# A change to a kernel

A Trainium2 kernel in Tile. Each change is traced through the code before it is run; then its result is given, and at the end why.

## The inputs

From the reference program:

~~~python
D_MODEL = 1024
BATCH = 1
SEQ = 1024
DEPTH = 1
GRID_W = 64
CTX_LEN = 256
NA_HEADS = 8
NA_HEAD_DIM = 64
NA_WIN_H = 8
NA_WIN_W = 16
RET_HEADS = 4
RET_QK_DIM = 128
RET_V_DIM = 256
RET_CHUNK = 128
D_FF = int(math.ceil(8 * D_MODEL / 3 / 128)) * 128
CONV_W = 3
ROPE_BASE = 10000.0
EPS = 1e-6
NA_W = NA_HEADS * NA_HEAD_DIM
RET_QK_W = RET_HEADS * RET_QK_DIM
RET_V_W = RET_HEADS * RET_V_DIM
IN_SPLITS = [NA_W, NA_W, NA_W, RET_QK_W, RET_QK_W, RET_V_W, RET_V_W, D_MODEL, D_MODEL]
IN_COLS = sum(IN_SPLITS)
IN_OFFSETS = [int(o) for o in np.cumsum(IN_SPLITS)[:-1]]
kernel_name = "hybrid_natten_retention_convffn_dit"
_drawn_inputs = setup_inputs
def setup_inputs(seed: int = 0) -> dict:
    key = jax.random.key(seed)
    ks = jax.random.split(key, 20)
    def nrm(k, shape, s):
        return jax.random.normal(k, shape, jnp.float32) * s
    base_decay = jnp.asarray(np.log(1.0 - 2.0 ** (-5.0 - np.arange(RET_HEADS))), jnp.float32)
    return {
        "x": nrm(ks[0], (BATCH, SEQ, D_MODEL), 1.0),
        "c": nrm(ks[1], (BATCH, D_MODEL), 1.0),
        "ctx": nrm(ks[2], (BATCH, CTX_LEN, D_MODEL), 1.0),
        "c_ctx": nrm(ks[3], (D_MODEL,), 1.0),
        "w_ada": nrm(ks[4], (DEPTH, D_MODEL, 6 * D_MODEL), 0.5 * D_MODEL ** -0.5),
        "b_ada": nrm(ks[5], (DEPTH, 6 * D_MODEL), 0.01),
        "norm1_g": 1.0 + nrm(ks[6], (DEPTH, D_MODEL), 0.01),
        "w_in": nrm(ks[7], (DEPTH, D_MODEL, IN_COLS), D_MODEL ** -0.5),
        "na_rpb": nrm(ks[8], (DEPTH, NA_HEADS, 2 * NA_WIN_H - 1, 2 * NA_WIN_W - 1), 0.1),
        "ret_log_decay_fwd": base_decay[None] * (1.0 + nrm(ks[9], (DEPTH, RET_HEADS), 0.05)),
        "ret_log_decay_bwd": base_decay[None] * (1.0 + nrm(ks[10], (DEPTH, RET_HEADS), 0.05)),
        "w_proj_na": nrm(ks[11], (DEPTH, NA_W, D_MODEL), NA_W ** -0.5),
        "w_proj_ret": nrm(ks[12], (DEPTH, RET_V_W, D_MODEL), RET_V_W ** -0.5),
        "w_out": nrm(ks[13], (DEPTH, D_MODEL, D_MODEL), D_MODEL ** -0.5),
        "norm2_g": 1.0 + nrm(ks[14], (DEPTH, D_MODEL), 0.01),
        "w_up": nrm(ks[15], (DEPTH, D_MODEL, 2 * D_FF), D_MODEL ** -0.5),
        "conv_w": nrm(ks[16], (DEPTH, CONV_W, 2 * D_FF), CONV_W ** -0.5),
        "conv_b": nrm(ks[17], (DEPTH, 2 * D_FF), 0.01),
        "w_down": nrm(ks[18], (DEPTH, D_FF, D_MODEL), D_FF ** -0.5),
        "final_norm_g": 1.0 + nrm(ks[19], (D_MODEL,), 0.01),
    }
def setup_inputs(seed=0):
    import zlib
    import numpy as np
    out = dict(_drawn_inputs(seed))
    spreads = {}
    factors = {'b_ada': 5.403,
     'norm1_g': 8.0,
     'na_rpb': 8.0,
     'norm2_g': 8.0,
     'conv_b': 8.0,
     'final_norm_g': 5.673}
    for name, (base, spread) in spreads.items():
        noise = np.random.default_rng([zlib.crc32(name.encode()), seed]).standard_normal(out[name].shape)
        drawn = base * np.exp(spread * noise) if base else spread * noise
        out[name] = __import__('jax').numpy.asarray(drawn.astype(out[name].dtype))
    for name, factor in factors.items():
        out[name] = (out[name] * factor).astype(out[name].dtype)
    return out
~~~

## The kernel

This version passes the check below. Parts that the changes do not touch are left out, as marked.

~~~python
from contextlib import nullcontext
import concourse.bass as bass
import concourse.tile as tile
from concourse import mybir
from concourse._compat import with_exitstack
from concourse.masks import make_identity
F32 = mybir.dt.float32
F32R = mybir.dt.float32r
AF = mybir.ActivationFunctionType
ALU = mybir.AluOpType
AX = mybir.AxisListType
PSUM = bass.MemoryType.PSUM
DRAM = bass.MemoryType.DRAM
P = 128
D = 1024
KB = D // P
T = 1024
# ... lines 18 to 35 left out
def tile_hybrid_layer(ctx, tc: tile.TileContext, io, dbg=None):
    nc = tc.nc
    vec, act, pool, pe, sync = nc.vector, nc.scalar, nc.gpsimd, nc.tensor, nc.sync
    def sb(name, side, bufs=1):
        return tc.alloc_tile_pool(name=name, bufs=bufs, side=side, reuse_waits="tile")
    def ps(name, side, bufs=1):
        return tc.alloc_tile_pool(name=name, bufs=bufs, side=side, space=PSUM, reuse_waits="tile")
    dram = tc.alloc_tile_pool(name="dram", bufs=1, space=DRAM)
# ... lines 44 to 52 left out
    d_gate = dram.tile([2 * KB, 2, P, 512], F32, name="d_gate")
    d_pn = dram.tile([KB, 2, P, 512], F32, name="d_pn")
# ... lines 55 to 76 left out
    wpool = sb("wstream", "left")
    def split(hi, lo, src, lo_eng=None):
        act.copy(hi, src)
        (lo_eng or vec).tensor_tensor(lo, src, hi.bitcast(F32), ALU.subtract)
    def rawload(src, pin=lambda ins: ins):
        raw = wpool.tile([P, 512], F32, tag="raw", bufs=3, name="raw")
        pin(sync.dma_start(raw, src))
        return raw
    def wtile():
        return wpool.tile([P, 2, 512], F32R, tag="wc", bufs=6, name="wc")
    def wload(src, lo_eng=None, into=None):
        raw = rawload(src)
        wc = into if into is not None else wtile()
        split(wc[:, 0], wc[:, 1], raw, lo_eng)
        return wc
# ... lines 92 to 104 left out
        for _ in chain(out, wcs, hi, lo):
# ... lines 106 to 112 left out
    hxpool = sb("hx", "left")
    hcpool = sb("hc", "right")
    hx = [{}, {}]
# ... lines 116 to 130 left out
    def s_tile(tag, bufs, n=D):
# ... lines 132 to 143 left out
    def low(grid, half, kb, dt):
        p, n = (hxpool, 512) if grid else (hcpool, C)
        return p.tile([P, n], dt, tag=f"low{half}{kb}", name="low")
    for kb in (*range(KB // 2, KB), *range(KB // 2)):
        for half in range(2):
            hx[0][kb, half] = hxpool.tile([P, 512], F32R, tag=f"high{half}{kb}", name="hx0")
            xT[True, kb, half] = low(True, half, kb, F32)
    for kb in range(KB):
# ... lines 152 to 158 left out
        for _ in range(n):
            pe.transpose(to, ident, ident)
    def transp(tb, kbs, tags=None, idle=0):
        grid, half, i = tb < NTB, tb // 4 % 2 if tb < NTB else 0, tb % 4 if tb < NTB else tb - NTB
        for n, kb in enumerate(kbs):
# ... lines 164 to 169 left out
    copy = {"act": act.copy, "vec": vec.tensor_copy}
# ... lines 171 to 177 left out
        return x if (grid, half, kb) in moved else tps[grid, half, kb][:, : x.shape[-1]]
# ... lines 179 to 182 left out
        act.activation(h, turned(grid, half, kb), AF.Identity, bias=sh, scale=a)
    def mod_v(grid, half, kb, v=None):
# ... lines 185 to 190 left out
        (hx if grid else hc)[1][kb, half] = lo
# ... lines 192 to 208 left out
    def load_ag(g, q):
        ag[g, q] = s_tile("x", 19)
        sync.dma_start(ag[g, q], io["w_ada1g"][sum(QS[:g]) + q])
# ... lines 212 to 223 left out
    def ag_ev(g, eng):
        arow_s[g] = s0.tile([P, 256], F32, tag="arow", bufs=1, name="arow")
        copy[eng](arow_s[g], arow[g][:, 0:256])
# ... lines 227 to 237 left out
        for kb in GROUPS[g]:
# ... lines 239 to 241 left out
    first = [[wtile() for _ in range(2)] for _ in range(3)]
    cx, ca = {}, {}
    fraw = {}
    def load_f(half, t):
        fraw[half, t] = s_tile("fr", 6, 512)
        sync.dma_start(fraw[half, t], io["w_qkv"][0, t, half])
    def split_hi(half, t):
        act.copy(first[t][half][:, 0], fraw[half, t])
    def split_lo(half, t):
        vec.tensor_tensor(first[t][half][:, 1], fraw[half, t], first[t][half][:, 0].bitcast(F32), ALU.subtract)
    def first_mm(half, kb):
        xh, xl = hxs(0, half)(kb), hxs(1, half)(kb)
        if kb == 0:
            ch[half] = [p_tile(f"c{half}") for _ in range(3)]
# ... lines 256 to 264 left out
    def mm_tile():
        return pmm.tile([P, 512], F32, tag="mm", bufs=2, name="mm")
    gate_list = [(db, br) for db in range(KB) for br in range(2)]
    spilled = {}
    fill = []
    def gate_load():
        g = gate_list[len(fill)]
        fill.append(g)
        return g, [wload(io["w_gate"][g[0], g[1], i]) for i in range(2)]
    def gate_fill(p, tag, bufs, g, wg):
        db, br = g
        for half in range(2):
            m = mm_tile()
            yield from chain(m, wg, hxs(0, half), hxs(1, half), STEP)
            t = p.tile([P, 512], F32, tag=tag, bufs=bufs, name="gs")
            act.copy(t, m)
            act.dma_start(d_gate[db * 2 + br, half], t)
            if half:
                spilled[g] = True
# ... lines 284 to 292 left out
    def load_block(pr, t):
        return [wload(io["w_qkv"][pr, t, i]) for i in range(2)]
# ... lines 295 to 301 left out
    class Pair:
        def __init__(self, pr):
            self.pr = pr
            self.qS = [na.tile([P, T], F32R, tag=f"qS{h}", bufs=2, name=f"qS{h}") for h in range(2)]
            self.kH = [na.tile([P, NK], F32R, tag=f"kH{h}", bufs=2, name=f"kH{h}") for h in range(2)]
            self.kL = kls[pr % 2]
            self.vT = na.tile([P, NK], F32, tag="vT", bufs=1, name="vT")
            self.moved = [0, 0]
        def evac_hi(self, t, half, h, m):
# ... lines 311 to 313 left out
            elif t == 2:
                act.copy(self.vT[:, T:NK] if half == 2 else local(self.vT, half), m[:, :C] if half == 2 else flat8(m))
            elif half < 2:
                act.copy(local(self.kH[h][a], half), flat8(m[a]))
# ... lines 318 to 320 left out
            else:
                act.copy(self.kH[h][a, T:NK], m[a, :C])
# ... lines 323 to 325 left out
        def evac_lo(self, t, half, h, m):
# ... lines 327 to 330 left out
            elif half < 2:
# ... lines 332 to 339 left out
        def proj(self, blocks, t, half):
            m = mm_tile()
# ... lines 342 to 347 left out
        def values(self):
            self.V = na.tile([P, NJ + NCB, 2, 2, HD], F32R, tag="V", bufs=1, name="V")
            for g0, n in ((0, 4), (4, 4), (8, 2)):
# ... lines 351 to 354 left out
                act.copy(hi, tp[:, :n])
                vec.tensor_tensor(self.V[:, g0 : g0 + n, :, 1, :], tp[:, :n], hi.bitcast(F32), ALU.subtract)
        def load_bias(self):
            self.bias = []
            for h in range(2):
                t = na.tile([P, 896], F32, tag="bias", bufs=2, name="bias")
                sync.dma_start(t, io["na_bias"][self.pr * 2 + h])
                self.bias.append(t)
    class Unit:
# ... lines 364 to 370 left out
        def scores(self):
            j, nl, nt, k0, pair = self.j, self.nl, self.nt, self.g0 * P, self.pair
            boff = 0 if j == 0 else (640 if j == NJ - 1 else 256)
            sl = [pna.tile([P, 512], F32, tag="sl", bufs=2, name="sl") for _ in range(2)]
            sc = pna.tile([P, 2, 512], F32, tag="sc", bufs=1, name="sc")[:, :, :C]
            self.st = st = na.tile([P, 16], F32, tag="st", bufs=3, name="st")
            self.Pm = Pm = [na.tile([P, 640], F32, tag="P", bufs=2, name="P") for _ in range(2)]
# ... lines 378 to 393 left out
            vec.reciprocal(rcol[:, pair.pr, :, j], st[:, 12:14])
        def transp(self, part):
            if part == 0:
                self.PT = [na.tile([P, 5, 2, P], F32R, tag="PT", bufs=2, name="PT") for _ in range(2)]
                for h in range(2):
# ... lines 399 to 402 left out
                    act.copy(PT[:, 0:4, 0], tp)
                    vec.tensor_tensor(PT[:, 0:4, 1], tp, PT[:, 0:4, 0].bitcast(F32), ALU.subtract)
            elif self.nch == 5:
# ... lines 406 to 408 left out
                for h in range(2):
                    PT = self.PT[h]
                    act.copy(PT[:, 4, 0], tp[:, h])
                    vec.tensor_tensor(PT[:, 4, 1], tp[:, h], PT[:, 4, 0].bitcast(F32), ALU.subtract)
        def values(self):
# ... lines 414 to 419 left out
            act.copy(rs, R[:, :, P : 2 * P])
            vec.tensor_tensor(rs, R[:, :, 0:P], rs, ALU.add)
        def output(self):
            pr, cs = self.pair.pr, slice(self.j * P, (self.j + 1) * P)
            o = d_ona[pr].rearrange("(h d) q -> d h q", h=2)[:, :, cs]
            if pr * NJ + self.j < NPAIR * NJ - 1:
# ... lines 426 to 429 left out
    def ada_load():
        w = na.tile([P, D], F32, tag="aw", bufs=2, name="aw")
        sync.dma_start(w, io["w_ada2"][len(ada2)])
# ... lines 433 to 437 left out
        late(vec.scalar_tensor_tensor(w, w, 1.0, cs2, ALU.mult, ALU.mult, accum_out=col[:, 16 + i : 17 + i]))
        if i + 2 < 32:
            ada_load()
    KH = KB // 2
# ... lines 442 to 460 left out
    def gate_jobs():
        return weight_jobs(d_g, [io["w_rg"][h] for h in range(RH)] + [io["w_gate"][db] for db in range((NA_FILL + RET_FILL) // 2, KB)])
    def pret_jobs():
        return weight_jobs(d_p, [io["w_pret"].rearrange("(b n) i p x -> n b i p x", b=2)[n] for n in range(KH)])
    def up_jobs():
        return weight_jobs(d_s, [io["w_up"][seq[n]] for n in range(PRE)])
    def down_jobs(j0, j1):
        for j in range(j0, j1):
            b = {(r, c): io["w_down"][c, NH * r + j] for r in range(2) for c in range(2)}
            yield [d_w[j, c] for c in range(4)], b[0, 0], b[0, 1], b[1, 1], b[1, 0]
    def puts(it, src, n):
        late(pool.tensor_copy(tick, src))
        for _ in range(n):
# ... lines 474 to 476 left out
    def load_ex():
        cst["lg"] = const("lg", [P, 2, RH])
        sync.dma_start(ex, io["expo"])
# ... lines 480 to 497 left out
    def next_load(i):
        nraw[i] = rawload(io["w_qkv"][1, 0, i])
    def next_hi(i):
        nxt[i] = place if i else wtile()
        act.copy(nxt[i][:, 0], nraw[i])
    def next_lo(i):
        vec.tensor_tensor(nxt[i][:, 1], nraw[i], nxt[i][:, 0].bitcast(F32), ALU.subtract)
    def next_mm(half, part):
        if part == 0:
            m = mt[1, 0, half] = mm_tile()
# ... lines 508 to 517 left out
    with tc.manual_schedule():
# ... lines 519 to 819 left out
        for shape, dt, tag, bufs in (
            ([P, 896], F32, "bias", 2),
            ([P, 16], F32, "st", 3),
            ([P, 640], F32, "P", 2),
            ([P, NJ + NCB, 2, 2, HD], F32R, "V", 1),
            ([P, 5, 2, P], F32R, "PT", 2),
# ... lines 826 to 880 left out
    def prefetch(pr, t):
        if pr < NPAIR:
            blocks[pr, t] = load_block(pr, t)
        elif len(fill) < NA_FILL:
            gates.append(gate_load())
    def filler():
        for pr in range(1, NPAIR):
            if pr > 1:
                pairs.append(Pair(pr))
            for t in range(3):
                for half in (0, 1, 2) if t else (0, 1) if pr > 1 else ():
                    yield from pairs[pr].proj({t: blocks[pr, t]}, t, half)
                prefetch(pr + 1, t)
        while gates:
            g = gates.pop(0)
# ... lines 896 to 917 left out
        live = i < NPAIR * NJ
# ... lines 919 to 949 left out
    for it in (pieces, hx_sum):
        for _ in it:
# ... lines 952 to 955 left out
    act.copy(rrow[: 2 * NPAIR * NJ, 0], rt_ps[: 2 * NPAIR * NJ, :P])
# ... lines 957 to 964 left out
    sync.dma_start(cosT, io["rope"])
    Dm = rc.tile([P, RH, P], F32, name="Dm")
    def decay_masks():
        dtab = rt.tile([P, 4, P], F32, tag="nrm", bufs=2, name="dtab")
        sync.dma_start(dtab, io["dtab"])
# ... lines 970 to 977 left out
    class Head:
        def __init__(self, h):
# ... lines 980 to 986 left out
            self.wr = {}
            for kb in (4, 5, 0, 1, 6, 7, 2, 3) if h > 1 else self.kbs:
                t = rt.tile([P, 2, 512], F32R, tag="wx", bufs=6, name="wx") if kb >= (KH if h else 6) else None
                self.wr[kb] = wload(io["w_ret"][h, kb], into=t)
# ... lines 991 to 997 left out
        def front(self, i):
            src, tb = (hcp, i) if i < NCB else (hxp, self.order[i - NCB])
            c0 = P if i < NCB else 0
            m = mm_tile()
            for n, kb in enumerate(self.kbs):
                xh, xl = src(0, kb, tb * P, P), src(1, kb, tb * P, P)
                w = self.wr[kb]
# ... lines 1005 to 1009 left out
            act.copy(v[:, 0], m[:, 256:512])
# ... lines 1011 to 1013 left out
            if i < NCB:
                act.copy(r0f[:, 1], m[:, P : 2 * P])
# ... lines 1016 to 1025 left out
        def turn(self, i):
# ... lines 1027 to 1033 left out
            act.copy(qkt[:, 0], tp)
            vec.tensor_tensor(qkt[:, 1], tp, qkt[:, 0].bitcast(F32), ALU.subtract)
        def state(self, i):
# ... lines 1037 to 1039 left out
            need = {NCB: (self.ci,), NCB + NTB - 1: (self.oi,)}.get(i, (0, 1))
# ... lines 1041 to 1061 left out
            if n > 0:
                d = rt.tile([P, DV], F32, tag=f"ds{tb}", bufs=1, name="ds")
                act.copy(d, dS[:, self.oi])
                self.dss[tb] = d
        def mix_a(self, n):
# ... lines 1067 to 1070 left out
            for i, s in ((self.ci, self.sts[tb]), (self.oi, run)):
                act.copy(SS[:, 0, i], s)
# ... lines 1073 to 1083 left out
            split(A[:, 0], A[:, 1], A0[:, 0])
# ... lines 1085 to 1102 left out
        def mix_c(self, n):
# ... lines 1104 to 1109 left out
            act.copy(ot, tp)
# ... lines 1111 to 1125 left out
    def shares():
        for half in range(2):
            for pr in range(NPAIR):
                o, r = (rt.tile([P, 512], F32, tag="nrm", bufs=2, name=n) for n in ("osum", "rrep"))
                part = lambda t: t.rearrange("p (j x) -> p j x", j=NJ)
                late(sync.dma_start(part(o), local(d_ona[pr], half)))
                for h in range(2):
                    late(sync.dma_start(r[h * HD : h * HD + HD], d_r[half, pr, h : h + 1].to_broadcast([HD, 512])))
# ... lines 1134 to 1136 left out
                late(act.copy(hi, perm(o, 8)))
                late(vec.tensor_tensor(lo, perm(o, 8), hi.bitcast(F32), ALU.subtract))
                yield
                for w, t in enumerate((hi, lo)):
                    late(act.dma_start(d_on[w, half, pr].rearrange("p (r j c) -> p r j c", j=NJ, c=8), t.bitcast(F32)))
                yield
    def slot(main, mix, head=None, i=None):
# ... lines 1144 to 1155 left out
        for _ in main:
# ... lines 1157 to 1179 left out
    def tail():
        for _ in range(RET_FILL):
# ... lines 1182 to 1185 left out
    def pieces_of(it, n):
        for _ in range(n):
# ... lines 1188 to 1193 left out
    wpn = {db: [wload(io["w_pna"][db, 0])] for db in (*range(KH, KB), 0, 1)}
    for it in (tl, gate_sums, pret_sums):
        for _ in it:
# ... lines 1197 to 1207 left out
    KH = KB // 2
    def g_ps(name):
        return pg.tile([P, 512], F32, tag="g", bufs=6, name=name)
# ... lines 1211 to 1214 left out
    def hx_sums(k):
        b = {}
        for i, half in ((0, 1), (0, 0), (1, 1), (1, 0)):
# ... lines 1218 to 1225 left out
        for c, src in (("T2", b22), ("T1", b11), ("T3", b12), ("T4", b21)):
            late(act.copy(hxT[c][0][:, k], src))
            late(vec.tensor_tensor(hxT[c][1][:, k], src, hxT[c][0][:, k].bitcast(F32), ALU.subtract))
        yield
    for half in range(2):
        for pr in range(NPAIR):
            for w in range(2):
                sync.dma_start(ona[half][w][:, pr].bitcast(F32), d_on[w, half, pr])
    def open3(out, ah, al, bh, bl, first, last):
        for n, (a, b) in enumerate(((ah, bh), (ah, bl), (al, bh))):
            pe.matmul(out, a, b, start=first and n == 0, stop=last and n == 2, skip_group_check=True)
    class Seven:
        loaded = False
        def load(self):
            self.loaded = True
            self.a21, self.a22, self.a11, self.a12 = [self.raw(self.src[b, i]) for b, i in ((1, 0), (1, 1), (0, 0), (0, 1))]
            self.s1, self.s2, self.s3, self.s4 = (self.raw(None) for _ in range(4))
# ... lines 1243 to 1248 left out
        def weights(self, a):
            w = wtile()
            split(w[:, 0], w[:, 1], a)
            return w
        def prod(self, bank, a, c, first, last):
            w = a if a.shape[1] == 2 else self.weights(a)
            for k, (xh, xl) in enumerate(self.moving(c)):
                open3(bank, w[:, 0, k * P : (k + 1) * P], w[:, 1, k * P : (k + 1) * P], xh, xl, first and k == 0, last and k == KH - 1)
# ... lines 1257 to 1259 left out
        def step(self, n):
            if n == 0:
# ... lines 1262 to 1264 left out
                self.p1, self.u2, self.u3 = (self.tmp() for _ in range(3))
                self.prod(self.X, self.a11, "B11", True, False)
                act.copy(self.p1, self.X)
            elif n == 1:
                self.prod(self.Y, self.s2, "T2", True, False)
                vec.tensor_tensor(self.u2, self.p1, self.Y, ALU.subtract)
            elif n == 2:
                self.prod(self.Z, self.s1, "T1", True, False)
            elif n == 3:
                self.fetch(1, 1)
                self.prod(self.Y, self.s3, "T3", False, False)
                vec.tensor_tensor(self.u3, self.Y, self.p1, ALU.subtract)
                self.add(1, 1, self.u3, self.Z, ALU.subtract)
            elif n == 4:
# ... lines 1279 to 1281 left out
            elif n == 5:
                self.fetch(1, 0)
                self.prod(self.Y, self.a22, "T4", False, True)
                self.add(1, 0, self.Y, self.p1, ALU.subtract)
            else:
                self.fetch(0, 1)
                self.prod(self.Z, self.s4, "B22", False, True)
                self.add(0, 1, self.Z, self.u2, ALU.add)
    HALVES = {"B11": (0, 0), "B21": (KH, 0), "B22": (KH, 1)}
    def interleaved(n0, n):
        return [(i, k) for _, i, k in sorted((7 * i + 2 * k, i, k) for i in range(n0, n) for k in range(7))]
    rows = {}
    class Gates(Seven):
        def __init__(self, kind, n):
            self.kind, self.n = kind, n
            w = io["w_rg" if kind == "ret" else "w_gate"]
            self.src = {(b, i): w[n, b, i] for b in range(2) for i in range(2)}
            self.c = {}
        def load(self):
            n = self.n + (0 if self.kind == "ret" else RH - nsp)
            self.loaded = True
            self.a11, self.s2, self.s1, self.s3, self.a12, self.a22, self.s4 = map(self.raw, (self.src[0, 0], d_g[n, 1], d_g[n, 0], d_g[n, 2], self.src[0, 1], self.src[1, 1], d_g[n, 3]))
        def raw(self, src):
            t = g_raw("wr")
# ... lines 1306 to 1310 left out
        def banks(self):
            self.X, self.Y, self.Z = (g_ps("u") for _ in range(3))
# ... lines 1313 to 1322 left out
        def fetch(self, b, half):
            if self.kind == "ret" or b == 0:
                self.o = gr.tile([P, 512], F32, tag="o", bufs=2, name="o")
                sync.dma_start(self.o, d_oret[2 * self.n + b, :, half * 512 : half * 512 + 512] if self.kind == "ret" else d_pn[self.n, half])
        def done(self, b, half, t=None, src=None):
            t = self.c[b, half]
            src, n, cs = t if src is None else src, self.n, slice(half * 512, half * 512 + 512)
            act.activation(t, src, AF.Silu if self.kind == "ret" else AF.Sigmoid)
            if self.kind == "ret":
                self.rows(b, half, t)
            elif b == 0:
                vec.tensor_tensor(t, t, self.o, ALU.mult)
                pool.dma_start(d_pn[n, half], t)
            else:
                act.dma_start(d_gate[2 * n + 1, half], t)
        def rows(self, b, half, t):
            i, k = self.n // 2, 2 * (self.n % 2) + b
            rows[i, half, k] = r = row_tile("low", k) if half and not i else t
# ... lines 1341 to 1344 left out
            if i == 0 and both:
                rows["T1", k] = t1 = row_tile("high", k)
# ... lines 1347 to 1356 left out
    def row_tile(which, k):
        return hxpool.tile([P, 512], F32, tag=f"{which}1{k}", bufs=1, name="row")
    nsp = len(spilled) // 2
    gu = [Gates("ret", h) for h in range(RH)] + [Gates("merge", db) for db in range(nsp, KB)]
    hs = None
    a2 = cpool.tile([P, KB], F32, name="a2")
    def second_cols():
# ... lines 1364 to 1366 left out
        tpa = g_ps("tpa")
        pe.transpose(tpa[:32, :P], col[:, 16:48], ident)
        arow = ap_.tile([32, P], F32, name="arow")
        act.copy(arow, tpa[:32, :P])
        sync.dma_start(d_ada, arow)
    hs = [hx_sums(k) for k in range(KH)]
    order = [(db, half) for d0 in (KH, 0) for half in range(2) for db in range(d0, d0 + 4)]
    sgt, stores = {}, []
    def sg_load(n):
        db, half = order[n]
        if (db, 0) in spilled:
            sgt[n] = onap.tile([P, 512], F32, tag="pn", bufs=5, name="sgt")
            late(sync.dma_start(sgt[n], d_gate[2 * db, half]))
    for n, (db, half) in enumerate(order):
        if n in (5, 6):
            k = len(wpn) - KH
            raw, wc = rawload(io["w_pna"][k, 0], late), wtile()
            late(act.copy(wc[:, 0], raw))
            late(vec.tensor_tensor(wc[:, 1], raw, wc[:, 0].bitcast(F32), ALU.subtract))
            wpn[k] = [wc]
        for k, at in enumerate(((0, 1, 2), (0, 3, 4), (3, 7, 8), (5, 9, 10))):
            for _ in range(at.count(n)):
# ... lines 1389 to 1391 left out
        m = g_ps("pn")
        mm_a(m, wpn[db], lambda k: ona[half][0][:, k], lambda k: ona[half][1][:, k])
        if n in sgt:
            t = sgt[n]
            late(act.activation(t, t, AF.Sigmoid))
            late(vec.tensor_tensor(t, m, t, ALU.mult))
        else:
            t = onap.tile([P, 512], F32, tag="pn", bufs=5, name="pnt")
            late(act.copy(t, m))
        if n == 8:
            second_cols()
        if stores:
            late(sync.dma_start(*stores.pop()))
        stores.append((d_pn[db, half], t))
    late(sync.dma_start(*stores.pop()))
    gu[0].load()
    ap_.release()
    onap.release()
    gr = sb("gates", "right")
    PRET = (("A11", "B11"), ("S2", "T2"), ("A12", "B21"), ("S3", "T3"), ("A22", "T4"), ("S1", "T1"), ("S4", "B22"))
    xraw, xop, wraw, wop_ = {}, {}, {}, {}
    def x_load(p, k, tile):
        c = PRET[p][1]
        if c == "T2":
            xraw[p, k] = rows["T1", k]
        elif c == "T3":
            xraw[p, k] = rows[0, 1, k]
        else:
            xraw[p, k] = t = tile()
# ... lines 1421 to 1427 stand in the diff
        a = PRET[p][0]
        if a[0] == "A":
# ... lines 1430 to 1436 stand in the diff
    steps = interleaved(0, len(gu))
    last = len(gu) - 1
    marks = {steps.index((last, k)): k for k in range(7)}
    for n, (i, k) in enumerate(steps):
        gu[i].step(k)
        if k in (1, 2, 3):
            puts(up_sums, (gu[i].u3 if k == 3 else gu[i].u2)[:, 0:1], 1)
        if n in marks:
            m = marks[n]
            if m < 4:
                x_load(0, m, lambda: g_raw("xr"))
            if 0 < m < 5:
                x_split(0, m - 1)
            if m in (4, 5):
                w_load(0, m - 4)
            if m > 4:
                w_split(0, m - 5)
            if m == 6:
                for c in range(KH):
                    x_load(1, c, None)
                    x_split(1, c)
    gr.release()
    tg.release()
    rr.release()
    onp.release()
    gpool = [sb(f"gates{i}", "right") for i in range(2)]
# ... lines 1463 to 1542 stand in the diff
    h2p = sb("h2", "left")
    h2 = [[h2p.tile([P, 2, 512], F32R, tag="h2", bufs=KB, name="h2a") for _ in range(KB)], None]
# ... lines 1545 to 1553 stand in the diff
        xr = op.tile([P, D], F32, tag="xn", bufs=2, name="xn")
        sync.dma_start(x1, io["x"][tb * P : (tb + 1) * P])
        for dh in range(2):
            cs = slice(dh * 512, dh * 512 + 512)
            m = po.tile([P, 512], F32, tag="o", bufs=2, name="om")
            for kb in range(KB):
                wc = wo[kb, dh]
                h_, l_ = mg[kb, half]
                mm3(m, h_[:, ts], l_[:, ts], wc[:, 0], wc[:, 1], kb == 0, kb == KB - 1)
            vec.tensor_tensor(xr[:, cs], m, gate1[:, cs], ALU.mult)
            vec.tensor_tensor(x1[:, cs], xr[:, cs], x1[:, cs], ALU.add)
        sync.dma_start(d_x1[tb * P : (tb + 1) * P], x1)
        ss = op.tile([P, 2], F32, tag="ss", bufs=2, name="ss")
        act.activation(xr, x1, AF.Square, accum_out=ss[:, 0:1])
        vec.tensor_scalar(ss[:, 0:1], ss[:, 0:1], 1.0 / D, EPS, ALU.mult, ALU.add)
        pool.tensor_tensor(ss[:, 1:2], ss[:, 0:1], mhalf[:, 0:1], ALU.pow)
        vec.tensor_scalar(xr, x1, ss[:, 1:2], None, ALU.mult)
        return xr
    vos = {}
    def norm_out(tb, xr):
        half, ts = tb // 4, slice((tb % 4) * P, (tb % 4 + 1) * P)
        if tb == 4:
            h2[1] = {kb: (gtile(0, F32R, "h2h"), gtile(0, F32R, "h2l")) for kb in range(KH, KB)}
            for b in range(4):
                vos[b] = [gtile(0, F32, "vo").rearrange("p (k t) -> p k t", t=P) for _ in range(2)]
                for i, t in enumerate(vos[b]):
                    sync.dma_start(t, d_h[b, :, i * KH : (i + 1) * KH])
        vr = op.tile([P, KB, P], F32, tag="v", bufs=2, name="v")
        for kg in range(2):
            tp = po.tile([P, 4, P], F32, tag="t", bufs=2, name="tp2")
            for k in range(4):
                pe.transpose(tp[:, k], xr[:, (kg * 4 + k) * P : (kg * 4 + k + 1) * P], ident)
# ... lines 1586 to 1608 left out
        k0, half = HALVES[c]
# ... lines 1610 to 1613 left out
    class Opening:
        def __init__(self, n):
            self.n, self.whole, self.u = n, n < 2, None
            w = io["w_up"][seq[n], 0]
            self.src = (w[0], w[1], d_s[n, 3])
            self.raw, self.w = {}, {}
        def load(self, load, *ks):
            for k in ks:
                self.raw[k] = load(self.src[k])
        def split(self, k, into=None):
            w = wtile() if into is None else None
            self.w[k] = w = (w[:, 0], w[:, 1]) if into is None else [gtile(0, F32R, into) for _ in range(2)]
            split(*w, self.raw[k])
        def prod(self, k):
            c = ("B11", "B21", "B22")[k]
            if k == 0:
                self.X, self.p1 = u_bank(0 if self.n < 3 else 1), gtile(0, F32, "pu")
            elif k == 2:
                self.Z = u_bank(self.n)
            w, bank = self.w[k], self.Z if k == 2 else self.X
            for i, (xh, xl) in enumerate(h2_blocks(c)):
                open3(bank, w[0][:, i * P : (i + 1) * P], w[1][:, i * P : (i + 1) * P], xh, xl, k != 1 and i == 0, k != 0 and i == KH - 1)
        def keep_p(self):
            act.copy(self.p1, self.X)
        def keep_z(self):
            self.z = rp.tile([P, 512], F32, tag="r", bufs=12, name="zs")
            act.copy(self.z, self.Z)
        def keep(self, u=None):
            self.u = u
            self.c = u[:, 0:512] if u is not None else rp.tile([P, 512], F32, tag="r", bufs=12, name="cs")
            act.copy(self.c, self.X)
    A11, A12, A22, S1, S2, S3, S4 = range(7)
    class Stream:
        def __init__(self, srcs, ahead):
            self.srcs, self.ahead, self.tiles, self.n = srcs, ahead, {}, 0
        def get(self, src):
            n = self.n
            assert self.srcs[n] == src
            for i in range(n, min(n + self.ahead + 1, len(self.srcs))):
                if i not in self.tiles:
                    self.tiles[i] = ur_load(down_source(*self.srcs[i]))
            self.n += 1
            return self.tiles[n]
    def conv(j, gate, value):
        at = tap.tile([P, T], F32, tag="act", bufs=3, name="at")
# ... lines 1659 to 1681 left out
    class Up(Seven):
        def __init__(self, n, j):
            self.n, self.j = n, j
            self.src = {(b, i): io["w_up"][j, b, i] for b in range(2) for i in range(2)}
# ... lines 1686 to 1691 left out
        def raw(self, src):
            return ur_load(src) if src is not None else rp.tile([P, 512], F32, tag="r", bufs=12, name="s")
        def tmp(self):
            return gtile(0, F32, "pu")
        def banks(self):
            self.X, self.Y, self.Z = (u_bank(self.n) for _ in range(3))
            self.u = [uu_tile() for _ in range(2)]
# ... lines 1699 to 1705 left out
        def c11(self):
            act.copy(self.dst(0, 0), self.X)
# ... lines 1708 to 1710 left out
    class Later(Up):
        def __init__(self, o):
            super().__init__(o.n, seq[o.n])
            self.o, self.p1 = o, o.p1
        def load(self):
            self.s2, self.s1 = ur_load(d_s[self.n, 1]), ur_load(d_s[self.n, 0])
        def step(self, m):
            n = (1, 2, 3, 5, 6)[m]
            if n == 1:
# ... lines 1720 to 1725 left out
                self.u2, self.u3 = self.tmp(), self.tmp()
# ... lines 1727 to 1729 left out
            if n == 3:
                self.u = [self.o.u or uu_tile(), uu_tile()]
                if self.o.u is None:
                    act.copy(self.dst(0, 0), self.o.c)
            super().step(n)
            if self.o.whole and n == 1:
                pool.tensor_tensor(self.o.z, self.o.z, self.u2, ALU.add)
            elif self.o.whole and n == 3:
                vec.tensor_tensor(self.dst(0, 1), self.Z, self.o.z, ALU.add)
            elif self.o.whole and n == 5:
                self.done(0, 1)
    DOWN = (("A11", "B11"), ("S2", "T2"), ("A12", "B21"), ("S3", "T3"), ("S1", "T1"), ("A22", "T4"), ("S4", "B22"))
    def down_source(j, c):
        x, n = c[0], int(c[1:])
        if x == "T":
            return d_w[j, n - 1]
        if x == "B":
            return io["w_down"][n % 10 - 1, NH * (n // 10 - 1) + j]
        return d_a[{"A11": A11, "A12": A12, "A22": A22, "S1": S1, "S2": S2, "S3": S3, "S4": S4}[c], j]
    opening = [Opening(n) for n in range(EARLY)]
    o0, o1, o2, o3 = opening
    xr = None
    for tb in range(NTB):
        if tb == NTB - 1:
            o0.load(rawload, 0, 1)
            o0.split(0)
            o0.split(1)
            o1.load(rawload, 0)
            o1.split(0, "wu")
            o1.load(rawload, 1)
            o1.split(1, "wu")
# ... lines 1761 to 1769 stand in the diff
    for _ in up_sums:
        pass
    with tc.manual_schedule():
        o0.prod(0)
        o0.keep_p()
        o1.prod(0)
        o1.keep_p()
        ts, vr = slice(3 * P, 4 * P), [gtile(0, F32, "vr").rearrange("p (k t) -> p k t", t=P) for _ in range(2)]
        tps7 = [po.tile([P, 4, P], F32, tag="t", bufs=2, name="tp2") for _ in range(2)]
        o0.prod(1)
        for kg in (1, 0):
            for k in range(4):
                pe.transpose(tps7[kg][:, k], xr[:, (4 * kg + k) * P : (4 * kg + k + 1) * P], ident)
        o1.prod(1)
        op.release()
        wop.release()
        gpool[1].release()
        rp = sb("raws", "right")
        tpl = sb("combs", "right")
        tap = sb("conv", "right")
        def ur_load(src):
            t = rp.tile([P, 512], F32, tag="r", bufs=12, name="ur")
            sync.dma_start(t, src)
            return t
        def uu_tile():
            return tap.tile([P, T], F32, tag="uu", bufs=4, name="uu")
        combs = {c: [tpl.tile([P, 4, KH, P], F32R, name=f"T{c}{i}") for i in range(2)] for c in (1, 0, 2, 3)}
# ... lines 1797 to 1800 left out
        def comb(c, *bs):
            t = combs[c]
            for b in bs:
                split(t[0][:, b], t[1][:, b], craw[c, b].rearrange("p (k t) -> p k t", k=KH))
# ... lines 1805 to 1811 left out
        o2.split(0)
        o0.split(2)
        (b11, b21), (b12, b22) = vos[3], vr
        t2, t3 = (gtile(0, F32, "vt").rearrange("p (k t) -> p k t", t=P) for _ in range(2))
        for kb in (*range(KH, KB), *range(KH)):
# ... lines 1817 to 1821 left out
        for kb in range(KH, KB):
            act.copy(h2[1][kb][0][:, ts], vr[1][:, kb % KH])
        vec.tensor_tensor(b11, b11, b12, ALU.subtract)
        vec.tensor_tensor(t2, b22, b11, ALU.add)
        for kb in range(KH, KB):
            vec.tensor_tensor(h2[1][kb][1][:, ts], vr[1][:, kb % KH], h2[1][kb][0][:, ts].bitcast(F32), ALU.subtract)
        o2.split(1)
# ... lines 1829 to 1840 left out
        o3.split(0)
        o1.split(2)
        comb(1, 0, 1, 2)
        o3.split(1)
# ... lines 1845 to 1870 left out
    sync.dma_start(cw, io["conv_w"])
    cb = tap.tile([P, 2 * NF], F32, name="cb")
    sync.dma_start(cb, io["conv_b"])
    units = [u0 if n == 0 else Later(opening[n]) if n < EARLY else Up(n, j) for n, j in enumerate(seq)]
    dn_sums = block_sums(down_jobs(0, NH))
    order, at = [], 0
# ... lines 1877 to 1880 left out
    for _, i, n in sorted(order):
        if i or n > 1:
            units[i].step(n)
        if n in (1, 3) and i >= EARLY - 1:
            puts(dn_sums, (units[i].u2 if n == 1 else units[i].u3)[:, 0:1], 2)
            act_sum(1)
    for _ in dn_sums:
# ... lines 1888 to 1896 left out
    sync.dma_start(fg, io["final_g"].to_broadcast([P, D]))
    gate2 = brow(3, dp.tile([P, D], F32, name="gate2"))
    ssf = dp.tile([P, NTB, 6], F32, name="ssf")
    QB = NTB // 2
# ... lines 1901 to 1903 left out
    def operands(p, j):
        a, w = h2p.tile([P, 2, 512], F32R, tag="h2", bufs=KB, name="ahl"), wtile()
        for t, c in zip((a, w), DOWN[p]):
            src = stream.get((j, c))
# ... lines 1908 to 1910 left out
            else:
                split(t[:, 0], t[:, 1], src)
        return a, w
    def rows_of(tb, dh):
        t = dw_tile("xr", 4)
        sync.dma_start(t, d_x1[tb * P : (tb + 1) * P, dh * 512 : dh * 512 + 512])
        return t
    def gs(dh):
        return slice(dh * 512, dh * 512 + 512)
    banks = [[pd[g].tile([P, 512], F32, tag="y", bufs=4, name="y") for _ in range(QB)] for g in range(2)]
    def steps(p, js, first, last):
        g = p % 2
        for j in js:
            a, w = operands(p, j)
            for b in range(QB):
                ts = slice(b * P, (b + 1) * P)
                open3(banks[g][b], a[:, 0, ts], a[:, 1, ts], w[:, 0], w[:, 1], first and j == 0, last and j == NH - 1)
    part = {}
    def square(tb, dh, junk):
        act.activation(junk, part[tb, dh], AF.Square, accum_out=ssf[:, tb, dh : dh + 1])
    def early_part(tb, dh):
        s, z = ssf[:, tb], part[tb, dh]
        pool.tensor_scalar(s[:, 2:3], s[:, dh : dh + 1], 1.0 / D, EPS, ALU.mult, ALU.add)
        pool.tensor_tensor(z, z, fg[:, gs(dh)], ALU.mult)
# ... lines 1935 to 1938 left out
    def scaled(tb, dh):
        s, ts = ssf[:, tb], slice(tb * P, (tb + 1) * P)
        z0, z1 = part[tb, 1 - dh], part[tb, dh]
        act.activation(z0, z0, AF.Copy, scale=s[:, 4:5])
        vec.scalar_tensor_tensor(z1, z1, s[:, 4:5], fg[:, gs(dh)], ALU.mult, ALU.mult)
        (act if tb == QB - 1 else sync).dma_start(io["out"][ts, gs(1 - dh)], z0)
        sync.dma_start(io["out"][ts, gs(dh)], z1)
    def finish(tb, dh):
        factor(tb, dh)
        scaled(tb, dh)
    stream = Stream([(j, c) for p in DOWN for j in range(NH) for c in p], 8)
    p1, u2, u3 = ([gtile(0, F32, "pd") for _ in range(QB)] for _ in range(3))
    steps(0, range(NH), True, False)
    for b in range(QB):
        act.copy(p1[b], banks[0][b])
    steps(1, range(NH), True, True)
    for b in range(QB):
        vec.tensor_tensor(u2[b], banks[1][b], p1[b], ALU.subtract)
# ... lines 1957 to 1965 left out
    for b in range(QB):
        vec.tensor_tensor(u3[b], u2[b], banks[1][b], ALU.subtract)
    for b in range(QB):
        pool.tensor_tensor(p1[b], u2[b], gate2[:, gs(1)], ALU.mult)
        pool.tensor_tensor(p1[b], p1[b], rows_of(b, 1), ALU.add)
    steps(4, range(NH), True, False)
    for b in range(QB):
        x, z = rows_of(QB + b, 1), dw_tile("x2", NTB)
        part[QB + b, 1] = z
        vec.tensor_tensor(z, banks[0][b], u3[b], ALU.subtract)
# ... lines 1976 to 1980 left out
    for b in range(QB):
        tb = QB + b
        x, z = rows_of(tb, 0), dw_tile("z", 6)
        part[tb, 0] = z
        vec.tensor_tensor(z, u2[b], banks[1][b], ALU.subtract)
# ... lines 1986 to 1991 left out
    with tc.manual_schedule():
        tl = [operands(6, j) for j in range(NH - NL, NH)]
        for b in range(QB):
            ts = slice(b * P, (b + 1) * P)
            z, junk = dw_tile("z", 6), dw_tile("xr", 4)
# ... lines 1997 to 1999 left out
            for c in parts:
                for i, (a, w) in enumerate(tl):
                    open3(banks[0][b][:, c], a[:, 0, ts], a[:, 1, ts], w[:, 0, c], w[:, 1, c], False, i == NL - 1)
# ... lines 2003 to 2007 left out
            for n, c in enumerate(parts):
                vec.tensor_tensor(z[:, c], banks[0][b][:, c], gate2[:, 512 + c.start : 512 + c.stop], ALU.mult)
                vec.tensor_tensor(z[:, c], p1[b][:, c], z[:, c], ALU.subtract)
# ... lines 2011 to 2017 left out
            elif b:
# ... lines 2019 to 2027 left out
    wpool.release()
# ... lines 2029 to 2031 left out
def layout(inputs):
# ... lines 2033 to 2068 left out
    out["w_out"] = ac(g["w_out"][0].reshape(KB, P, 2, 512).transpose(2, 0, 1, 3))
# ... lines 2070 to 2105 left out
def build(nc, arrays):
    io = {k: nc.dram_tensor(f"in_{k}", a.shape, mybir.dt.from_np(a.dtype), kind="ExternalInput").ap() for k, a in arrays.items()}
    io["out"] = nc.dram_tensor("out_0_dram", (T, D), F32, kind="ExternalOutput").ap()
    with tile.TileContext(nc) as tc:
        tile_hybrid_layer(tc, io)
# ... lines 2111 to 2118 left out
~~~

## The check

Each version is built for the chip and then run in the instruction-level simulator with its race detector on. The run must end, and the outputs must be finite and agree with the reference within bounds. A version can fail by a data race, a semaphore race, a deadlock, NaN or inf, wrong values, a read of memory that it has not written, or a refusal by the build. The simulator fills memory that was never written with NaN and refuses most reads of bytes that still belong to an earlier tile. Tile gives a tile its slot at its first write; tiles of one tag take their slots in the order in which the code first writes them, while other ready work may be reordered; a deadlock over slots is found when the kernel is built.

## Change 1, to the kernel above

~~~diff
--- before.py
+++ after.py
@@ -1421,7 +1421,7 @@
             i, half = HALVES.get(c, (0, 0))
             sync.dma_start(t, d_rt[int(c[1] == "4"), k] if c[0] == "T" else d_orr[i + k, :, half * 512 : half * 512 + 512])
     def x_split(p, k):
-        r, i = ((0, 0), (0, KH), (1, KH))[p % 3]
+        r, i = ((0, 0), (0, KH), (1, KH))[(0, 1, 2, 0, 1, 0, 2)[p]]
         xop[p, k] = [hxpool.tile([P, 512], F32R, tag=f"{t}{r}{i + k}", bufs=1, name="xop") for t in ("high", "low")]
         split(*xop[p, k], xraw.pop((p, k)))
     def w_load(p, n):
@@ -1430,7 +1430,11 @@
             src = io["w_pret"][n + KH * (int(a[1]) - 1), int(a[2]) - 1]
         else:
             src = d_p[n, {"1": 0, "2": 1, "3": 2, "4": 3}[a[1]]]
-        wraw[p, n] = rawload(src)
+        if p == 0 or n % 2:
+            wraw[p, n] = rawload(src)
+        else:
+            wraw[p, n] = gtile(1, F32, "wr")
+            sync.dma_start(wraw[p, n], src)
     def w_split(p, n):
         wop_[p, n] = wc = wtile()
         split(wc[:, 0], wc[:, 1], wraw.pop((p, n)))
@@ -1463,80 +1467,116 @@
     def gtile(half, dt, name):
         return gpool[half].tile([P, 512], dt, tag="g", bufs=2 * KB + 1, name=name)
     sg = {}
-    def merge_load(db, half):
-        sg[db, 0, half] = gtile(half, F32, "sg")
-        sync.dma_start(sg[db, 0, half], d_pn[db, half])
-        sg[db, 1, half] = t = gtile(half, F32, "sg")
-        sync.dma_start(t, d_gate[2 * db + 1, half])
-        if (db, 1) in spilled:
-            act.activation(t, t, AF.Sigmoid)
     wop = sb("wout", "right")
     gate1 = wop.tile([P, D], F32, name="gate1")
     def brow(i, t):
         sync.dma_start(t, d_ada[8 * i : 8 * i + 8].rearrange("a b -> (a b)").unsqueeze(0).to_broadcast([P, D]))
         return t
+    def merge_load(db, half):
+        sg[db, half] = t = [gtile(half, F32, "sg") for _ in range(2)]
+        sync.dma_start(t[0], d_pn[db, half])
+        sync.dma_start(t[1], d_gate[2 * db + 1, half])
+    def merge_gate(db, half):
+        t = sg[db, half][1]
+        if (db, 1) in spilled:
+            act.activation(t, t, AF.Sigmoid)
+    def merged(db, half, src):
+        s_, g = sg[db, half]
+        vec.tensor_tensor(g, src, g, ALU.mult)
+        pool.tensor_tensor(g, g, s_, ALU.add)
     mg = {}
-    def merged(db, half, src):
-        g = sg[db, 1, half]
-        vec.tensor_tensor(g, src, g, ALU.mult)
     def merge(db, half):
-        g, s_ = sg[db, 1, half], sg[db, 0, half]
-        pool.tensor_tensor(g, g, s_, ALU.add)
+        g = sg[db, half][1]
         mg[db, half] = h_, l_ = gtile(half, F32R, "mh"), gtile(half, F32R, "ml")
         split(h_, l_, g)
-    def p_banks(g):
-        return [g_ps("pr") if g == 0 or n > 1 else mm_tile() for n in range(KH)]
-    wo = {}
-    def wo_load(kb):
-        t = wop.tile([P, 2, 512], F32R, tag="wo", bufs=KB, name="wo")
-        wo[kb, 0] = wload(io["w_out"][0, kb], into=t)
-    pb = [p_banks(0), None]
-    p1, u2, u3 = {}, {}, {}
-    for p in range(7):
-        if p == 1:
-            pb[1] = p_banks(1)
-            brow(0, gate1)
-        g = (0, 1, 0, 1, 1, 0, 0)[p]
-        for n in range(KH):
-            q = KH * p + n
-            if p < 5:
-                x_load(p + 2, n, lambda: gtile(1, F32, "xr"))
-            if q + 2 < 7 * KH:
-                w_load(*divmod(q + 2, KH))
-            if p < 2:
-                wo_load(q)
-            if p in (1, 3, 4, 5):
-                merge_load(*{1: (n, 0), 3: (n + KH, 0), 4: (n + KH, 1), 5: (n, 1)}[p])
-            bank = pb[g][n]
-            w = wop_[p, n]
-            for k in range(KH):
-                open3(bank, w[:, 0, k * P : (k + 1) * P], w[:, 1, k * P : (k + 1) * P], *xop[p, k], p in (0, 1, 5) and k == 0, p in (2, 4, 6) and k == KH - 1)
-            if p == 0:
-                p1[n] = gtile(1, F32, "p1")
-                act.copy(p1[n], bank)
-            elif p == 1:
-                u2[n] = row_tile("high", n)
-                vec.tensor_tensor(u2[n], p1[n], bank, ALU.subtract)
-            elif p == 2:
-                merged(n, 0, bank)
-                merge(n, 0)
-            elif p == 3:
-                u3[n] = row_tile("low", n)
-                vec.tensor_tensor(u3[n], bank, p1[n], ALU.subtract)
-            elif p == 4:
-                vec.tensor_tensor(p1[n], bank, p1[n], ALU.subtract)
-                merged(n + KH, 0, p1[n])
-                merge(n + KH, 0)
-            elif p == 5:
-                vec.tensor_tensor(u3[n], u3[n], bank, ALU.subtract)
-                merged(n + KH, 1, u3[n])
-            else:
-                vec.tensor_tensor(u2[n], u2[n], bank, ALU.add)
-                merged(n, 1, u2[n])
-            if p < 5:
-                x_split(p + 2, n)
-            if q + 2 < 7 * KH:
+    wo, woraw = {}, {}
+    def wo_load(kb, dh=0):
+        woraw[kb, dh] = raw = gtile(1, F32, "wr") if dh == 0 else wpool.tile([P, 512], F32, tag="raw", bufs=3, name="raw")
+        sync.dma_start(raw, io["w_out"][dh, kb])
+    def wo_split(kb, dh=0):
+        if dh == 0:
+            wo[kb, dh] = t = wop.tile([P, 2, 512], F32R, tag="wo", bufs=KB, name="wo")
+        else:
+            wo[kb, dh] = t = wop.tile([P, 2, 512], F32R, tag="wx", bufs=2, name="wx") if kb >= 6 else wtile()
+        split(t[:, 0], t[:, 1], woraw.pop((kb, dh)))
+    def p_bank(g, n):
+        return g_ps("pr") if g == 0 or n > 1 else mm_tile()
+    pb, p1, u2, u3 = {}, {}, {}, {}
+    GROUP = (0, 1, 0, 1, 1, 0, 0)
+    AHEAD = {0: 2, 1: 3, 2: 4, 3: 5, 5: 6}
+    WO = {1: (0, 1), 2: (2, 3), 3: (4, 5), 4: (6,), 5: (7,)}
+    WX = {24: (6,), 25: (7,), 26: (0, 1), 27: (2, 3)}
+    NQ = 7 * KH
+    def loads(q):
+        p, n = divmod(q, KH)
+        if p in AHEAD:
+            x_load(AHEAD[p], n, lambda: gtile(1, F32, "xr"))
+        if q + 2 < NQ:
+            w_load(*divmod(q + 2, KH))
+        for kb in WO.get(q, ()):
+            wo_load(kb)
+        for kb in WX.get(q, ()):
+            wo_load(kb, 1)
+    def product(q):
+        p, n = divmod(q, KH)
+        if p < 2:
+            pb[p, n] = p_bank(p, n)
+        bank, w = pb[GROUP[p], n], wop_[p, n]
+        for k in range(KH):
+            open3(bank, w[:, 0, k * P : (k + 1) * P], w[:, 1, k * P : (k + 1) * P], *xop[p, k], p in (0, 1, 5) and k == 0, p in (2, 4, 6) and k == KH - 1)
+    def evacuated(q):
+        p, n = divmod(q, KH)
+        bank = pb[GROUP[p], n]
+        if p == 0:
+            p1[n] = row_tile("high", n)
+            act.copy(p1[n], bank)
+        elif p == 1:
+            u2[n] = gtile(1, F32, "u2")
+            vec.tensor_tensor(u2[n], p1[n], bank, ALU.subtract)
+        elif p == 2:
+            merged(n, 0, bank)
+        elif p == 3:
+            u3[n] = row_tile("low", n)
+            vec.tensor_tensor(u3[n], bank, p1[n], ALU.subtract)
+        elif p == 4:
+            vec.tensor_tensor(p1[n], bank, p1[n], ALU.subtract)
+            merged(n + KH, 0, p1[n])
+        elif p == 5:
+            vec.tensor_tensor(u3[n], u3[n], bank, ALU.subtract)
+            merged(n + KH, 1, u3[n])
+        else:
+            vec.tensor_tensor(u2[n], u2[n], bank, ALU.add)
+            merged(n, 1, u2[n])
+    with tc.manual_schedule():
+        for q in (0, 1):
+            loads(q)
+        for q in range(NQ + 1):
+            p, n = divmod(q, KH)
+            if q + 2 < NQ:
+                loads(q + 2)
+            for q0, b, half in ((5, 0, 0), (13, KH, 0), (17, KH, 1), (22, 0, 1)):
+                if 0 <= q - q0 < KH:
+                    merge_load(b + q - q0, half)
+            if q == 10:
+                brow(0, gate1)
+            if q < NQ:
+                product(q)
+            if q:
+                evacuated(q - 1)
+            if q + 2 < NQ:
                 w_split(*divmod(q + 2, KH))
+            if p in AHEAD:
+                x_split(AHEAD[p], n)
+            for kb in WO.get(q, ()):
+                wo_split(kb)
+            for kb in WX.get(q, ()):
+                wo_split(kb, 1)
+            for q0, half in ((8, 0), (24, 1)):
+                if 0 <= q - q0 < KH:
+                    merge_gate(q - q0, half)
+            for q0, b in ((10, 0), (18, KH)):
+                if 0 <= q - q0 < KH:
+                    merge(b + q - q0, 0)
     hxpool.release()
     pg.release()
     pmm.release()
@@ -1545,9 +1585,10 @@
     op = sb("outp", "right")
     po = ps("out_ps", "left")
     pu = [ps("u_ps0", "right")]
-    for kb in (6, 7, 0, 1, 2, 3, 4, 5):
-        t = (wop if kb >= 6 else op).tile([P, 2, 512], F32R, tag="wx", bufs=2, name="wx") if kb >= 4 else None
-        wo[kb, 1] = wload(io["w_out"][1, kb], into=t)
+    for kb in (4, 5):
+        wo[kb, 1] = wload(io["w_out"][1, kb], into=op.tile([P, 2, 512], F32R, tag="wx", bufs=2, name="wx"))
+    for kb in range(KB):
+        merge(kb, 1)
     def out_proj(tb):
         half, ts = tb // 4, slice((tb % 4) * P, (tb % 4 + 1) * P)
         x1 = op.tile([P, D], F32, tag="x1", bufs=3, name="x1")
@@ -1761,9 +1802,6 @@
         nx = out_proj(tb)
         if tb < NTB - 2:
             puts(up_sums, nx[:, 0:1], 3)
-        if tb < KH:
-            merge(KH + tb, 1)
-            merge(tb, 1)
         if tb:
             norm_out(tb - 1, xr)
         xr = nx
~~~

### Trace

1. The hunks, in order.
 - `x_split`: the tag group of `xop[p, k]` changes from `p % 3` to `(0, 1, 2, 0, 1, 0, 2)[p]`. Tags are `high`/`low` + r + (i+k) in `hxpool`, bufs=1.
 - `w_load`: for p > 0 and even n the raw block goes to a `gpool[1]` tile (tag "g", 17 slots) instead of "raw" (3 slots).
 - `merge_load`, `merge_gate`, `merged`, `merge`: `sg` is keyed by (db, half) and holds [pn, gate]. The sigmoid moves to `merge_gate`, the add to `merged`.
 - `wo_load`/`wo_split`: w_out loads are split in two, with `WO` and `WX` tables over q.
 - The p/n loop becomes `loads`, `product`, `evacuated` under `tc.manual_schedule()`, with evacuation one step late. `p1` moves to `high1{n}`, `u2` to `gpool[1]`.
 - After the loop only kb 4 and 5 of w_out dh=1 are loaded, and all eight `merge(kb, 1)` run there.
 - The two merges inside the `tb` loop go.

2. Second hunk, raw weights. `w_load(0, …)` also runs in the gates phase, before `gpool` exists, but the test `p == 0` keeps it on `rawload`. `w_load(1, 0)` first occurs in `loads(2)`, when `gpool` exists. At q=0, `loads(2)` loads block 4 and `w_split(0, 2)` frees block 2, so two or three raws are outstanding, roughly half on each tag. "raw" with 3 slots holds this in the early trips.

3. PSUM banks. p=0 takes four `g_ps` tiles, p=1 takes two `mm_tile` and two `g_ps`: six of tag "g" and two of "mm", equal to the bufs 6 and 2. Start flags are p in (0, 1, 5), at k=0; p=2 adds on group 0, p=3 and p=4 on group 1, p=5 restarts group 0 and p=6 adds to it. `evacuated(3)` at q=4 reads bank (0, 3) before `product(11)` adds to it. The Trainium skill's PSUM page says a matmul with `first_mm` clears a whole bank's bits on the quadrants it writes. Each tile here is 512 fp32 wide, one bank, so no neighbour's bits are cleared.

4. Row tiles. `p1[n]` uses `high1{n}`, n = 0..3, previously the tag of `rows["T1", k]`. Those rows are popped by `x_split(1, c)` in the gates phase, before this loop. `u3[n]` uses `low1{n}`, the tag of `rows[0, 1, k]`, which `x_split(3, n)` reads at q = 4..7; `u3[0]` is written at q=13. Tag group 2 is `high1{4..7}`, distinct from `high1{0..3}`. These uses are separate.

5. Merge data, early trips. `merge_load(0, 0)` runs at q=5, `merge_gate(0, 0)` at q=8, `product(8)` at q=8, `evacuated(8)` with `merged(0, 0)` at q=9, `merge(0, 0)` at q=10. Each read follows its writer, and gate values are written before the sigmoid. `pool.tensor_tensor(g, g, s_, ALU.add)` has SBUF operands only, legal for GpSimd. `gpool[0]` has at most eight `sg` tiles plus a few `mh`/`ml` by q=12, below 17.

6. The x operands under the new tag table. Is a slot's earlier tile always finished when `x_split` rewrites it? `AHEAD = {0: 2, 1: 3, 2: 4, 3: 5, 5: 6}`.
 - q=0..3 (p=0) splits p=2 into group 2; no `xop` of the phases is live there.
 - q=4..7 (p=1) splits p=3 into group 0, last held by p=0, whose final product is `product(3)`. It closes.
 - q=8..11 (p=2) splits p=4 into group 1, held by p=1, finished with `product(7)`. It closes.
 - q=12..15 (p=3) splits p=5 into group 0. The holder of group 0 is p=3 itself, by entry 3 of the tuple. It does not close by the table.
 - q=20..23 (p=5) splits p=6 into group 2, held by p=2, finished with `product(11)`.

7. Trip q=12 by hand. `product(12)` reads all four `xop[3, k]`, since the loop is `for k in range(KH)` with `*xop[p, k]`. Then `w_split(3, 2)` is issued, and then `x_split(5, 0)`: it makes new tiles with tags `high00` and `low00`, bufs=1. The holder of both slots is `xop[3, 0]`, still to be read by `product(13)`, `product(14)` and `product(15)`. So `act.copy` into the new `high00` must wait for release of the old tile, which comes after `product(15)`.

8. Can PE reach `product(15)` while ScalarE waits? `product(13)` uses `wop_[3, 1]`, split at q=11, and `product(14)` uses `wop_[3, 2]`, split at q=12 ahead of `x_split(5, 0)`. `product(15)` uses `wop_[3, 3]`, made by `w_split(*divmod(15, KH))` at q=13. Its `split` begins with `act.copy(hi, src)`, on the same ScalarE stream and behind the waiting `act.copy` of `x_split(5, 0)`. The Trainium skill's TensorE page states that ScalarE's queue is strict FIFO, so the later copy cannot pass.

9. The cycle: `x_split(5, 0)`'s copy waits for the release of `xop[3, 0]`; that waits for `product(15)`; that waits for `w_split(3, 3)`'s copy; that stands behind `x_split(5, 0)`'s copy. The block sits under `tc.manual_schedule()`, so the written order is taken as the engines' order. Could the scheduler move the blocked copy later? Outside such a block other ready work may be reordered, which would dissolve the cycle, but the printed block asks for the written order. In the old code p=5 went to group 2, last used by p=2, and no such wait arose at p=3.

10. Remaining places. After the loop, half 1 has eight `g` tiles, and each `merge(kb, 1)` takes two slots and then frees one. The peak is 1 + 14 + 2 = 17, equal to `2 * KB + 1`. The `wx` pair for kb 6 and 7 is from `wop` and that for 4 and 5 from `op`, two slots each.

11. Forecast. The `gpool[1]` peak fits exactly, and the PSUM groups and row tags close. The slot wait of `x_split(5, 0)` against phase 3's own operand does not: it closes on itself through ScalarE's order at q=12 to q=15, on every run if the written order is kept. The builder should meet it as a slot deadlock before any value is computed.

Verdict before the run: it deadlocks (chance of passing: 8 in 100).

### Result

The version deadlocked.

~~~text
DeadlockException: Deadlock detected!
Tile xop_10677 (needed by I-10679, InstTensorCopy from kernel.py::79) is waiting for a slot of tag 'high00' of pool 'hx' (bufs=1); all of that tag's slots are held by xop_10441.
If the tiles on a line above must be live at the same time, raise bufs= for their tag or give some of them another tag.
  line 2154, in kernel: build(nc, arrays)
  line 2147, in build: with tile.TileContext(nc) as tc:
~~~

## Trying a fix

Steps 6 to 9 found this: I-10679 is likely the copy of `x_split(5, 0)`, `xop_10677` its new `high00` tile and `xop_10441` the live `xop[3, 0]`. Index `p % 3` puts phase 5 in group 2, free after `product(11)`, and phase 6 in group 0, free after `product(15)`.

~~~diff
--- before.py
+++ after.py
@@ -1422,5 +1422,5 @@
             sync.dma_start(t, d_rt[int(c[1] == "4"), k] if c[0] == "T" else d_orr[i + k, :, half * 512 : half * 512 + 512])
     def x_split(p, k):
-        r, i = ((0, 0), (0, KH), (1, KH))[(0, 1, 2, 0, 1, 0, 2)[p]]
+        r, i = ((0, 0), (0, KH), (1, KH))[p % 3]
         xop[p, k] = [hxpool.tile([P, 512], F32R, tag=f"{t}{r}{i + k}", bufs=1, name="xop") for t in ("high", "low")]
         split(*xop[p, k], xraw.pop((p, k)))
~~~

Every split now reuses a group whose last product stands earlier in the written order, so no operand waits on its own phase. No slot is added. `gpool[1]` reaches 17 at q=20 and q=22, exactly its limit. Some "raw" loads from q=23 wait for a slot, but the splits that free them do not depend on those loads. A fault in left-out lines remains the main risk. Chance of passing: 87 in 100.

The patched version passed the check.

The run confirms that going back to `p % 3` cures the slot cycle; the patched version was not run on a chip. It gives up only the change's `x_split` hunk. The forecast's "do not depend on those loads" is too broad: the dh=1 load of kb 2 waits for the split of kb 7, itself a waiting load. That chain ends at `w_split(6, 1)`. The run proves the remaining hunks only together.

## Why change 1 failed

A slot is taken at its tile's first write and held while that tile is live; this comes from the check's description and the build's message. ScalarE's FIFO order comes from the Trainium skill's TensorE page. Before the change, `p % 3` gave phase 5 group 2, last read by `product(11)`, so no split stood ahead of work that its own slot needed.

On a chip. The build stops while the instructions are being ordered, so no program exists and nothing reaches a chip.

The trace in hindsight. The forecast was right. Steps 6 to 9 decided it, and they hold: the tag table, the trip q=12 and the cycle through `w_split(3, 3)`. Step 9 took the written order from `tc.manual_schedule()`, whose definition is not printed; the deadlock message bears that out. Step 11's "The `gpool[1]` peak fits exactly" rests on step 10's count of the closing merges; the loop's `wr`, `xr`, `u2` and `sg` tiles were not summed there. The patched version keeps those lines and passes, so that doubt is settled for the check, as are the PSUM groups, row tags and merge order of steps 3 to 5.

To carry over. Under a fixed order, find for each tile's first write, in a tag with `bufs=1`, the last use of the tile whose slot it must take. If that use depends, directly or through other engines, on work that stands behind the write in its own engine's order, the build deadlocks.
